# A change to a kernel

A Trainium2 kernel in raw Bass. Each change is traced through the code before it is run; then its result is given, and at the end why.

## The inputs

From the reference program:

~~~python
D_MODEL = 1024
BATCH = 1
SEQ = 2048
DEPTH = 1
CTX_LEN = 256
GRID_W = 64
MIX_W = 2 * D_MODEL
SSD_W = MIX_W // 2
HY_W = MIX_W - SSD_W
SSD_HEADDIM = 64
SSD_HEADS = SSD_W // SSD_HEADDIM
SSD_GROUPS = 2
SSD_STATE = 128
SSD_CONV = 3
CHUNK = 128
HY_CONV = 3
HY_EMB = 33
HY_BANDS = (HY_EMB - 1) // 2
HY_FILT_W = 64
HY_TARGET = 1e-2
HY_FAST_PCT = 0.3
HY_SLOW_PCT = 1.5
HY_MIN_DECAY = math.log(HY_TARGET) / HY_SLOW_PCT
HY_MAX_DECAY = math.log(HY_TARGET) / HY_FAST_PCT
EPS = 1e-6
XBC_W = SSD_W + 2 * SSD_GROUPS * SSD_STATE
COL_ZS = 0
COL_XBC = COL_ZS + SSD_W
COL_DT = COL_XBC + XBC_W
COL_ZH = COL_DT + 2 * SSD_HEADS
COL_HY = COL_ZH + HY_W
IN_W = COL_HY + 3 * HY_W
kernel_name = 'hymba_ssd_hyena_prefix_dit'
~~~

The reference program's inputs, by name, type and shape:

~~~text
x: float32 [1, 2048, 1024]
c: float32 [1, 1024]
ctx: float32 [1, 256, 1024]
c_ctx: float32 [1024]
norm_w: float32 [1, 1024]
ada_w: float32 [1, 1024, 3072]
ada_b: float32 [1, 3072]
w_in: float32 [1, 1024, 6688]
ssd_conv_w: float32 [1, 3, 1536]
ssd_conv_b: float32 [1, 1536]
dt_bias: float32 [1, 2, 16]
a_log: float32 [1, 2, 16]
d_skip: float32 [1, 2, 16]
hy_conv_w: float32 [1, 3, 3072]
hy_conv_b: float32 [1, 3072]
filt_w1: float32 [1, 33, 64]
filt_b1: float32 [1, 64]
filt_w2: float32 [1, 64, 64]
filt_b2: float32 [1, 64]
filt_w3: float32 [1, 64, 64]
filt_b3: float32 [1, 64]
filt_w4: float32 [1, 64, 2048]
filt_freq: float32 [1, 64]
hy_bias: float32 [1, 1024]
gnorm_w: float32 [1, 2048]
w_out: float32 [1, 2048, 1024]
final_norm_w: float32 [1024]
~~~

## The kernel

This version passes the check below. Parts that the changes do not touch are left out, as marked.

~~~python
from contextlib import ExitStack
import numpy as np
import concourse.bass as bass
# ... lines 4 to 9 stand in the diff
BANK = 512
D = 1024
KT = D // P
SEQ, CTX = 2048, 256
TOK = SEQ + CTX
CHUNK = 128
NC_LAT, NC_CTX = SEQ // CHUNK, CTX // CHUNK
NCH = NC_LAT + NC_CTX
GRID_W = 64
HEADS, HEADDIM, GROUPS, STATE = 16, 64, 2, 128
HPG = HEADS // GROUPS
XBC_T = (D + 2 * GROUPS * STATE) // P
COL_ZS = 0
COL_XBC = COL_ZS + D
COL_DT = COL_XBC + XBC_T * P
# ... lines 25 to 27 left out
FW = 64
EMB = 33
N_FFT = 2 * SEQ
RIN, ROUT = 16, 256
# ... lines 32 to 34 left out
TWO_PI = 2.0 * np.pi
ROUNDER = 1.5 * 2.0 ** 23
# ... lines 37 to 39 left out
def chained(eng, sem, start=0):
    count = [0]
    def step(ins):
        count[0] += 1
        ins.then_inc(sem, 1)
        eng.wait_ge(sem, start + count[0])
    return step
LEAD = 20
def lead(eng, *sems, unit=1):
    for s in sems:
# ... lines 50 to 55 stand in the diff
    def first(rows):
        ang = 2 * np.pi * ((rows[:, None] * k1) % ROUT) / ROUT
        re, im = np.cos(ang), -np.sin(ang)
        im[:, 0] = (-1.0) ** rows
        return np.stack([re, im], 1)
    fwd = np.stack([first(q), first(ROUT - 1 - q)], 1)
    n2, j = np.arange(RIN), np.arange(RIN)
    mats = np.zeros((NG, 5, 2, FG, RIN, 2, FG, RIN))
    S, A, B, G1, G2 = (mats[:, m] for m in range(5))
    for g in range(NG):
        for l in range(FG):
# ... lines 67 to 69 left out
            ang = 2 * np.pi * ((n2[:, None] * bins) % N_FFT) / N_FFT
# ... lines 71 to 96 left out
    ang = 2 * np.pi * ((k1[:, None] * q) % ROUT) / ROUT
    er, ei = 2 * np.cos(ang) / N_FFT, -2 * np.sin(ang) / N_FFT
    er[0], ei[0] = 1 / N_FFT, (-1.0) ** q / N_FFT
    return fwd.astype(f32), np.ascontiguousarray(mats, dtype=f32), np.stack([er, ei], 1).astype(f32)
def shape_constants():
# ... lines 102 to 106 left out
    feats = np.concatenate([t, np.cos(f * w), -np.sin(f * w)], axis=1)
    lo, hi = np.log(1e-2) / 1.5, np.log(1e-2) / 0.3
# ... lines 109 to 114 left out
    return {
        "k_fwd": fwd, "k_mats": mats, "k_back": back,
        "k_feats": np.ascontiguousarray(feats.T, dtype=f32), "k_deltas": deltas[None, :],
        "k_mt": mt.astype(f32), "k_eye": np.eye(P, dtype=f32), "k_tri": tri.astype(f32),
    }
def prepare(nc, t, keep):
    with ExitStack() as ph:
        def sem(name):
            return nc.alloc_semaphore(name)
        def sb(name, shape, dt=F32):
# ... lines 125 to 152 stand in the diff
        tr = psum("tr", [P, 2, BANK])
        c_in, net_in, small_in, silu_done, wide_done = (sem(n) for n in ("c_in", "net_in", "small_in", "silu_done", "wide_done"))
        ada_in = [sem(f"ada_in{i}") for i in range(RING)]
# ... lines 156 to 163 stand in the diff
        block = ph.enter_context(nc.Block())
        @block.sync
        def _(sp):
            with nc.allow_non_contiguous_dma(reason="small vectors by column"):
                sp.dma_start(c_col[:, :, 0], t["c"][0].rearrange("(k p) -> p k", p=P)).then_inc(c_in, 16)
                sp.dma_start(c_col[:, :, 1], t["c_ctx"].rearrange("(k p) -> p k", p=P)).then_inc(c_in, 16)
            ada_k = t["ada_w"][0].rearrange("(k p) n -> k p n", p=P)
            for k in range(KT):
                if k >= RING:
                    sp.wait_ge(ada_used, k - RING + 1)
                sp.dma_start(ada[:, k % RING], ada_k[k]).then_inc(ada_in[k % RING], 16)
                if k == RING - 1:
                    for g in range(2):
                        sp.dma_start(xg[:, g], x_dram[g]).then_inc(x_in[g], 16)
            for g in range(2, 5):
                sp.wait_ge(tr_done, KT * (g - 1))
                sp.dma_start(xg[:, g % 2, 0:tiles[g]], x_dram[g]).then_inc(x_in[g % 2], 16)
# ... lines 181 to 187 stand in the diff
                for n in range(3):
                    pool.dma_start(fb[:, n:n + 1], t[f"filt_b{n + 1}"].rearrange("a c -> c a")).then_inc(net_in, 16)
                pool.dma_start(freq[:], t["filt_freq"].rearrange("a c -> c a")).then_inc(net_in, 16)
# ... lines 191 to 197 stand in the diff
                a = slice(4 * g, 4 * g + tiles[g])
                pool.wait_ge(sq_done, 4 * g + tiles[g])
                step(pool.tensor_scalar(rstd[:, a], ss[:, a], 1.0 / D, EPS, ALU.mult, ALU.add))
                pool.tensor_tensor(rstd[:, a], rstd[:, a], halves[:, a], ALU.pow).then_inc(rstd_done, 1)
        @block.scalar
        def _(act):
            def squares_of(g):
# ... lines 205 to 211 stand in the diff
                act.activation(hT[:, 0:SEQ], ang[:], ACT.Sin).then_inc(sin_done, 1)
            def modulate(g):
                r = 0 if g < 4 else 1
# ... lines 215 to 221 stand in the diff
            sines(0)
            squares_of(0)
            squares_of(1)
            sines(1)
            act.wait_ge(mod_ready, 1)
# ... lines 227 to 236 left out
        def _(pe):
            def net(layer):
                w = w1[:] if layer == 0 else w23[:, layer - 1]
                if layer:
                    pe.wait_ge(sin_done, layer)
                for c in range(4):
# ... lines 243 to 249 stand in the diff
                for k in range(KT):
                    n = KT * g + k
                    if n >= 2:
                        pe.wait_ge(tr_used, n - 1)
                    for a in range(tiles[g]):
                        ins = pe.transpose(tr[:, n % 2, a * P:(a + 1) * P], xg[:, g % 2, a, k * P:(k + 1) * P], eye[:])
                    ins.then_inc(tr_done, 1)
            pe.wait_ge(net_in, 16 * 8)
            net(0)
            pe.wait_ge(wide_done, 1)
            for k in range(KT):
                pe.wait_ge(ada_in[k % RING], 16 * (k // RING + 1))
# ... lines 262 to 269 left out
            pe.wait_ge(small_in, 64)
# ... lines 271 to 276 left out
        def _(dve):
            step = chained(dve, v_step)
            def angles(layer):
                for c in range(4):
                    n = 4 * layer + c
                    dve.wait_ge(net_mm, n + 1)
# ... lines 283 to 292 stand in the diff
                for a in range(tiles[g]):
# ... lines 294 to 302 stand in the diff
            dve.wait_ge(small_in, 64)
            for r in range(2):
# ... lines 305 to 317 stand in the diff
            return nc.alloc_semaphore(name)
        def sb(name, shape, dt=F32):
            return ph.enter_context(nc.sbuf_tensor("f_" + name, shape, dt))
        def psum(name, shape):
            return ph.enter_context(nc.psum_tensor("f_" + name, shape, F32))
        hT = keep["hT"]
        w4 = sb("w4", [FW, 2, D])
# ... lines 325 to 334 left out
        w_in_, net_now, mt_done, h_mm, win_done, taps_done, f_mm = (
# ... lines 336 to 390 left out
        def _(dve):
            lead(dve, taps_done, out_im)
            dve.wait_ge(w_in_, 64)
            with dve.Fori(0, RIN) as n2:
# ... lines 395 to 398 left out
                dve.tensor_copy(mt_now[:], mt[:, bass.ds(n2, 1)].rearrange("p a s -> p (a s)")).then_inc(mt_done, 1)
# ... lines 400 to 410 left out
                    dve.wait_ge(stored[h], nth(n2 - 1, 16))
                    dve.tensor_copy(out[:, h, 1], f_ps[:, h, 1]).then_inc(out_im, 1)
def conv_taps(dve, step, tile, ps, taps, rows, width):
    a = tile.rearrange("p (r w) -> p r w", w=width)
# ... lines 415 to 420 stand in the diff
            return nc.alloc_semaphore(name)
        def sb(name, shape, dt=F32):
# ... lines 423 to 457 stand in the diff
                for a in range(3):
                    cols = slice(a * D, (a + 1) * D)
                    for k in range(3):
                        sp.dma_start(taps[:, a, :, k], t["hy_conv_w"][0, k, cols].rearrange("(m p) -> p m", p=P)).then_inc(consts, 16)
# ... lines 462 to 495 stand in the diff
                            pe.wait_ge(u_done, nth(4 * c + n - 2))
                            for a in range(4):
                                ins = pe.transpose(tr[:, n % 2, a * P:(a + 1) * P], vv[:, 4 * n + a::RIN], eye[:])
                            ins.then_inc(tr_mm, 1)
                for n in range(4):
                    pe.wait_ge(u_done, nth(4 * c + n))
                    pe.wait_ge(re_done, nth(4 * c + n - 1))
                    pe.wait_ge(im_done, nth(4 * c + n - 1))
                    for r in range(2):
                        ins = pe.matmul(st[:, r], fwd[:, r], u[:, 4 * n:4 * n + 4].rearrange("p a c -> p (a c)"), start=True, stop=True)
                    ins.then_inc(st_mm, 1)
        @block.scalar
        def _(act):
            lead(act, z_done, u_done, re_done, cv_mid)
            act.wait_ge(consts, 16 * 13)
# ... lines 511 to 518 stand in the diff
                        act.wait_ge(pj_mm, nth(16 * c + 4 * j + q))
                        cols = part[:, j, q * BANK:(q + 1) * BANK]
                        if j == 3:
                            act.activation(cols, pj[:, q], ACT.Silu).then_inc(z_done, 1)
                        else:
                            act.activation(cols, pj[:, q], ACT.Identity, bias=taps_now[:, j, 3:4], scale=taps_now[:, j, 1:2]).then_inc(cv_mid, 1)
                    if j == 2:
                        act.wait_ge(st_mm, nth(4 * (c - 1) + 3))
# ... lines 527 to 536 stand in the diff
            dve.wait_ge(consts, 16 * 13)
            with dve.Fori(0, HY_T) as c:
                dve.wait_ge(cv_mid, nth(12 * c - 1))
                dve.wait_ge(cv_done, nth(12 * c - 1))
                for j in range(3):
                    ins = dve.tensor_copy(taps_now[:, j], taps[:, CONV_AT[j], bass.ds(c, 1)].rearrange("p a k -> p (a k)"))
# ... lines 543 to 545 left out
                for j in range(3):
                    for q in range(4):
                        n = 12 * c + 4 * j + q
                        dve.wait_ge(cv_mid, nth(n))
# ... lines 550 to 566 stand in the diff
def project_xbc(nc, t, keep, pre, first, tiles, with_z):
    with ExitStack() as ph:
        def sem(name):
            return nc.alloc_semaphore(name)
        def sb(name, shape, dt=F32):
# ... lines 572 to 594 stand in the diff
            "tr_mm", "xk_done", "xt_out", "xk_out", "z_out", "dt_done", "dt_tr", "dt_copied"))
        w_cols = t["w_in"][0].rearrange("(k p) n -> p k n", p=P)
        block = ph.enter_context(nc.Block())
        chunks = [(q, q * BANK, BANK) for q in range(4)] + [(4, SEQ, CTX)]
        def bank(q):
# ... lines 600 to 611 stand in the diff
                cols = slice(first * P, (first + tiles) * P)
# ... lines 613 to 619 stand in the diff
                sp.dma_start(t["xbc_t"][first + c], xt[:]).then_inc(xt_out, 16)
                if with_z:
                    sp.wait_ge(z_done, nth(4 * c + 3))
                    sp.dma_start(t["zs_t"][c], zt[:]).then_inc(z_out, 16)
                sp.wait_ge(xk_done, nth(QUADS * c + QUADS - 1))
                sp.dma_start(t["xbc"][:, :, bass.ds((first + c) * P, P)].rearrange("n p c -> p n c"), xk[:]).then_inc(xk_out, 16)
            sp.wait_ge(xt_out, nth(tiles - 1, 16))
            sp.wait_ge(xk_out, nth(tiles - 1, 16))
            if with_z:
                sp.wait_ge(z_out, nth(tiles - 1, 16))
# ... lines 630 to 666 stand in the diff
                    ins = pe.transpose(tr[:, n // 16, 32 * (n % 16):32 * (n % 16) + 32], dtT[:, n * P:(n + 1) * P], eye[0:32, 0:32])
                ins.then_inc(dt_tr, 1)
# ... lines 669 to 675 stand in the diff
                for q, at, width in chunks:
                    act.wait_ge(mm, nth(MM * c + q))
                    act.activation(conv[:, at:at + width], bank(q), ACT.Identity, bias=taps_now[:, 3:4], scale=taps_now[:, 1:2]).then_inc(cv_mid, 1)
                act.wait_ge(cv_done, nth(5 * c + 4))
                act.wait_ge(tr_mm, nth(QUADS * c - 1))
                act.wait_ge(xt_out, nth(c - 1, 16))
                act.activation(xt[:], conv[:], ACT.Silu).then_inc(x_done, 1)
                if with_z:
                    act.wait_ge(z_out, nth(c - 1, 16))
                    for q in range(4):
                        act.wait_ge(mm, nth(MM * c + 5 + q))
                        act.activation(zt[:, q * BANK:(q + 1) * BANK], pj[:, q], ACT.Silu).then_inc(z_done, 1)
# ... lines 688 to 700 stand in the diff
                for q, at, width in chunks:
# ... lines 702 to 712 stand in the diff
                dve.tensor_copy(dt_raw[:].rearrange("p n h -> p (n h)")[:, BANK:32 * NCH], tr[:, 1, 0:32 * NCH - BANK]).then_inc(dt_copied, 1)
                dve.wait_ge(dt_copied, 1)
def spectra(nc, t, keep):
    with ExitStack() as ph:
        def sem(name):
            return nc.alloc_semaphore(name)
        def sb(name, shape, dt=F32):
            return ph.enter_context(nc.sbuf_tensor("g_" + name, shape, dt))
        def psum(name, shape):
            return ph.enter_context(nc.psum_tensor("g_" + name, shape, F32))
        SLOTS = 2
# ... lines 724 to 727 left out
        prod = sb("prod", [P, 2, 2, BANK])
# ... lines 729 to 735 left out
        def rows(name, g, r):
# ... lines 737 to 759 left out
        def _(pe):
            lead(pe, x_mm, v_mm)
            def forward(g, s, h):
                cols = slice(h * BANK, (h + 1) * BANK)
# ... lines 764 to 818 left out
def hyena_back(nc, t, keep):
    with ExitStack() as ph:
        def sem(name):
            return nc.alloc_semaphore(name)
        def sb(name, shape, dt=F32):
            return ph.enter_context(nc.sbuf_tensor("c_" + name, shape, dt))
        def psum(name, shape):
            return ph.enter_context(nc.psum_tensor("c_" + name, shape, F32))
        ssh = keep["ssh"]
        CT, SLOTS = D // P, 2
# ... lines 829 to 832 left out
        vv = sb("vv", [P, SLOTS, SEQ])
        gate = sb("gate", [P, SLOTS, SEQ])
# ... lines 835 to 841 left out
        consts, y_mm, y_sum, y_done, sq_done, s_mm, s_done, skip_done, ones_done = (sem("c_" + n) for n in (
# ... lines 843 to 922 left out
ROWS_SHAPE = [NC_LAT, 2, 3, HEADS * CHUNK]
# ... lines 924 to 928 left out
def ssd_scales(nc, t, keep):
    with ExitStack() as ph:
        def sem(name):
            return nc.alloc_semaphore(name)
        def sb(name, shape, dt=F32):
            return ph.enter_context(nc.sbuf_tensor("q_" + name, shape, dt))
# ... lines 935 to 947 left out
        rows = sb("rows", [HEADS, SEQ])
        parts = sb("parts", [HEADS, 2, 3, SEQ], BF16)
# ... lines 950 to 952 left out
        consts, v_step, e_in, e_out, log_done, exp_a, da_done, sums, rows_mm, rows_used, expo, stored = (sem("q_" + n) for n in (
            "consts", "v_step", "e_in", "e_out", "log_done", "exp_a", "da_done", "sums", "rows_mm", "rows_used", "expo", "stored"))
        weights, a_ready, parts_done = sem("q_weights"), sem("q_a_ready"), sem("q_parts_done")
# ... lines 956 to 977 left out
        def _(pe):
            pe.wait_ge(da_done, 1)
            for side in range(2):
                cols = slice(side * HEADS, (side + 1) * HEADS)
# ... lines 982 to 1038 left out
        def sem(name):
            return nc.alloc_semaphore(name)
        def sb(name, shape, dt=F32):
            return ph.enter_context(nc.sbuf_tensor("r_" + name, shape, dt))
# ... lines 1043 to 1106 left out
def ssd_and_out(nc, t, keep):
    with ExitStack() as ph:
        def sem(name):
            return nc.alloc_semaphore(name)
        def sb(name, shape, dt=F32):
            return ph.enter_context(nc.sbuf_tensor("o_" + name, shape, dt))
        def psum(name, shape):
            return ph.enter_context(nc.psum_tensor("o_" + name, shape, F32))
        dt, te, cd, ssh, gate_row = keep["dt_raw"], keep["to_end"], keep["chunk_decay"], keep["ssh"], keep["gate_row"]
# ... lines 1116 to 1157 left out
        S = {n: sem("o_" + n) for n in names.split()}
        early = [sem(f"o_early{s}") for s in range(2)]
# ... lines 1160 to 1164 left out
        def pairs(eng, body, head=0, count=NC_LAT // 2 - 1):
# ... lines 1166 to 1272 left out
        def _(pe):
# ... lines 1274 to 1285 left out
            def quad(n, k):
# ... lines 1287 to 1291 left out
                for side in range(2):
                    if k < 4:
                        for a in range(4):
                            cols = slice((4 * k + a) * P, (4 * k + a + 1) * P)
                            ins = pe.matmul(d_ps[:, side, a * P:(a + 1) * P], row_j[:, side, cols], row_i[:, side, cols], start=True, stop=True)
                    else:
                        for par in range(2):
                            src = row_i[0:3, side].rearrange("q (m two i) -> q two m i", two=2, i=P)[:, par, 4 * (k - 4):4 * (k - 4) + 4]
                            ins = pe.matmul(d_ps[64 * par:64 * par + 64, side], ones_b[:], src, start=True, stop=True)
                ins.then_inc(S["s_mm"], 1)
            def rest(n, i, s):
                for f in range(2):
# ... lines 1304 to 1314 left out
                    for a in range(4):
                        for par in range(2):
                            hd = 8 * f + 2 * a + par
                            out = y_ps[64 * par:64 * par + 64, a * P:(a + 1) * P]
                            cols = slice(hd * HEADDIM, (hd + 1) * HEADDIM)
# ... lines 1320 to 1331 left out
            def quarter(n, k):
                half, part = k // 2, k % 2
# ... lines 1334 to 1337 left out
                for a in range(KT):
                    src = ys[:, a] if part == 0 else yh[:, a]
# ... lines 1340 to 1366 left out
        def _(act):
# ... lines 1368 to 1373 left out
            def exp(n, k):
                act.wait_ge(S["dm_done"], nth(4 * n + k))
                cols = es[:, 4 * k:4 * k + 4]
# ... lines 1377 to 1416 left out
        def _(dve):
# ... lines 1418 to 1441 left out
            def least(n, k):
                dve.wait_ge(S["dc_done"], nth(6 * n + k))
                cols = es[:, 4 * k:4 * k + 4].rearrange("p h i -> p (h i)")
# ... lines 1445 to 1461 left out
            def out_part(n, half):
                cols = slice(half * BANK, (half + 1) * BANK)
# ... lines 1464 to 1535 left out
            pairs(dve, body)
INPUTS = ["x", "c", "ctx", "c_ctx", "norm_w", "ada_w", "ada_b", "w_in", "ssd_conv_w", "ssd_conv_b", "dt_bias", "a_log",
          "d_skip", "hy_conv_w", "hy_conv_b", "filt_w1", "filt_b1", "filt_w2", "filt_b2", "filt_w3", "filt_b3", "filt_w4",
          "filt_freq", "hy_bias", "gnorm_w", "w_out", "final_norm_w"]
def program(nc, t):
# ... lines 1541 to 1560 stand in the diff
SCRATCH = {
    "f_spec": [RIN, 2, P, D],
    "u_spec": [RIN, 2, P, D],
    "v_spec": [RIN, 2, P, D],
    "vv_t": [KT, P, SEQ],
    "gate_t": [KT, P, SEQ],
    "yh_t": [KT, P, SEQ],
# ... lines 1568 to 1572 left out
def kernel(**inputs):
# ... lines 1574 to 1583 left out
    t["rows"] = nc.dram_tensor("scratch_rows", ROWS_SHAPE, BF16, kind="Internal").ap()
# ... lines 1585 to 1588 left out
~~~

## The check

Each version is built for the chip and then run in the instruction-level simulator with its race detector on. The run must end, and the outputs must be finite and agree with the reference within bounds. A version can fail by a data race, a semaphore race, a deadlock, NaN or inf, wrong values, a read of memory that it has not written, or a refusal by the build. The simulator fills memory that was never written with NaN and refuses most reads of bytes that still belong to an earlier tile.

## Change 1, to the kernel above

~~~diff
--- before.py
+++ after.py
@@ -4,6 +4,7 @@
 from concourse import mybir
 F32 = mybir.dt.float32
 BF16 = mybir.dt.bfloat16
+F32R = mybir.dt.float32r
 ALU = mybir.AluOpType
 ACT = mybir.ActivationFunctionType
 P = 128
@@ -50,6 +51,12 @@
         eng.sem_inc(s, LEAD * unit)
 def nth(n, unit=1):
     return (n + LEAD + 1) * unit
+def product(pe, out, w, x, at, width, contraction):
+    pairs = ((0, 0), (0, 1), (1, 0))
+    for k in range(contraction):
+        for n, (a, b) in enumerate(pairs):
+            ins = pe.matmul(out, w[a](k), x[b][:, k, at:at + width], start=(k == 0 and n == 0), stop=(k == contraction - 1 and n == 2))
+    return ins
 def dft_tables():
     f32 = np.float32
     q, k1 = np.arange(P), np.arange(P)
@@ -125,28 +132,38 @@
             return ph.enter_context(nc.sbuf_tensor("p_" + name, shape, dt))
         def psum(name, shape):
             return ph.enter_context(nc.psum_tensor("p_" + name, shape, F32))
-        xnT, hT, eye, gate_row = keep["xnT"], keep["hT"], keep["eye"], keep["gate_row"]
-        RING = 3
+        hT, eye, gate_row = keep["hT"], keep["eye"], keep["gate_row"]
+        parts = [(keep["x_hi"], keep["x_lo"]), (keep["c_hi"], keep["c_lo"])]
+        RING = 5
+        early = keep["early"]
+        at = [0]
+        def place(rows, *dims):
+            n = int(np.prod(dims))
+            at[0] += n
+            return early[0:rows, at[0] - n:at[0]]
+        ada = place(P, RING, 3 * D).rearrange("p (r n) -> p r n", r=RING)
+        s_wide = place(P, KT, P).rearrange("p (k n) -> p k n", k=KT)
+        ada_b_gate = place(P, D)
+        feats = place(EMB, SEQ)
+        assert at[0] <= 2 * KT * SEQ
+        at[0] = 2 * KT * SEQ
+        turns = place(FW, SEQ)
+        squares = place(P, D)
         c_col = sb("c_col", [P, KT, 2])
         s_col = sb("s_col", [P, KT, 2])
-        s_wide = sb("s_wide", [P, KT, P])
-        ada = sb("ada", [P, RING, 3 * D])
         ada_b_col = sb("ada_b_col", [P, 2 * KT])
-        ada_b_gate = sb("ada_b_gate", [P, D])
         norm_w = sb("norm_w", [P, KT])
         mod = sb("mod", [P, 2, 2, KT])
         xg = sb("xg", [P, 2, 4, D])
-        squares = sb("squares", [P, D])
         ss = sb("ss", [P, NCH])
         rstd = sb("rstd", [P, NCH])
         halves = sb("halves", [P, NCH])
-        feats = sb("feats", [EMB, SEQ])
+        xn = sb("xn", [P, 2, BANK])
         w1 = sb("w1", [EMB, FW])
         w23 = sb("w23", [FW, 2, FW])
         fb = sb("fb", [FW, 3])
         freq = sb("freq", [FW, 1])
         ang = sb("ang", [FW, SEQ])
-        turns = sb("turns", [FW, SEQ])
         mod_ps = psum("mod_ps", [P, 2 * KT, 2])
         gate_ps = psum("gate_ps", [P, D])
         net_ps = psum("net_ps", [FW, 2, BANK])
@@ -156,8 +173,8 @@
         x_in = [sem(f"x_in{i}") for i in range(2)]
         ada_used, mod_done, mod_ready, v_step = (sem(n) for n in ("ada_used", "mod_done", "mod_ready", "p_v_step"))
         net_mm, net_out, net_ang, sin_done = (sem(n) for n in ("net_mm", "net_out", "net_ang", "sin_done"))
-        sq_done, rstd_done, x_scaled, tr_done, tr_used, pool_step = (
-            sem(n) for n in ("sq_done", "rstd_done", "x_scaled", "tr_done", "tr_used", "pool_step"))
+        sq_done, rstd_done, x_scaled, tr_done, tr_used, pool_step, hi_done, lo_done = (
+            sem(n) for n in ("sq_done", "rstd_done", "x_scaled", "tr_done", "tr_used", "pool_step", "hi_done", "lo_done"))
         tiles = [4, 4, 4, 4, NC_CTX]
         x_dram = [t["x"][0].rearrange("(g a p) d -> g p a d", a=4, p=P)[g] for g in range(4)]
         x_dram.append(t["ctx"][0].rearrange("(a p) d -> p a d", p=P))
@@ -181,7 +198,7 @@
         @block.gpsimd
         def _(pool):
             with nc.allow_non_contiguous_dma(reason="small vectors by column"):
-                pool.dma_start(feats[:], t["k_feats"]).then_inc(net_in, 16)
+                pool.dma_start(feats, t["k_feats"]).then_inc(net_in, 16)
                 pool.dma_start(w1[:], t["filt_w1"][0]).then_inc(net_in, 16)
                 pool.dma_start(w23[:, 0], t["filt_w2"][0]).then_inc(net_in, 16)
                 pool.dma_start(w23[:, 1], t["filt_w3"][0]).then_inc(net_in, 16)
@@ -191,7 +208,7 @@
                 pool.dma_start(eye[:], t["k_eye"]).then_inc(small_in, 16)
                 pool.dma_start(norm_w[:], t["norm_w"][0].rearrange("(k p) -> p k", p=P)).then_inc(small_in, 16)
                 pool.dma_start(ada_b_col[:], t["ada_b"][0, 0:2 * D].rearrange("(k p) -> p k", p=P)).then_inc(small_in, 16)
-                pool.dma_start(ada_b_gate[:], t["ada_b"][0, 2 * D:3 * D].partition_broadcast(P)).then_inc(small_in, 16)
+                pool.dma_start(ada_b_gate, t["ada_b"][0, 2 * D:3 * D].partition_broadcast(P)).then_inc(small_in, 16)
             step = chained(pool, pool_step)
             step(pool.memset(halves[:], -0.5))
             for g in range(5):
@@ -205,7 +222,7 @@
                 act.wait_ge(x_in[g % 2], 16 * (g // 2 + 1))
                 for a in range(tiles[g]):
                     n = 4 * g + a
-                    act.activation(squares[:], xg[:, g % 2, a], ACT.Square, accum_out=ss[:, n:n + 1]).then_inc(sq_done, 1)
+                    act.activation(squares, xg[:, g % 2, a], ACT.Square, accum_out=ss[:, n:n + 1]).then_inc(sq_done, 1)
                     act.wait_ge(sq_done, n + 1)
             def sines(layer):
                 act.wait_ge(net_ang, layer + 1)
@@ -215,7 +232,10 @@
                 for k in range(KT):
                     w = P * tiles[g]
                     act.wait_ge(tr_done, KT * g + k + 1)
-                    act.activation(xnT[:, k, g * BANK:g * BANK + w], tr[:, k % 2, 0:w], ACT.Identity,
+                    n = KT * g + k
+                    if n >= 2:
+                        act.wait_ge(lo_done, n - 1)
+                    act.activation(xn[:, k % 2, 0:w], tr[:, k % 2, 0:w], ACT.Identity,
                                    bias=mod[:, 0, r, k:k + 1], scale=mod[:, 1, r, k:k + 1]).then_inc(tr_used, 1)
             act.wait_ge(c_in, 32)
             act.activation(s_col[:], c_col[:], ACT.Silu).then_inc(silu_done, 1)
@@ -243,7 +263,7 @@
                     n = 4 * layer + c
                     if n >= 2:
                         pe.wait_ge(net_out, n - 1)
-                    src = feats if layer == 0 else hT
+                    src = feats if layer == 0 else hT[:]
                     pe.matmul(net_ps[:, n % 2], w, src[:, c * BANK:(c + 1) * BANK], start=True, stop=True).then_inc(net_mm, 1)
             def transposes(g):
                 pe.wait_ge(x_scaled, g + 1)
@@ -283,10 +303,10 @@
                     dve.tensor_scalar(ang[:, c * BANK:(c + 1) * BANK], net_ps[:, n % 2], fb[:, layer:layer + 1], freq[:, 0:1],
                                       ALU.add, ALU.mult).then_inc(net_out, 1)
                 dve.wait_ge(net_out, 4 * layer + 4)
-                step(dve.tensor_scalar(turns[:], ang[:], 1.0 / TWO_PI, ROUNDER, ALU.mult, ALU.add))
-                step(dve.tensor_scalar(turns[:], turns[:], -ROUNDER, None, ALU.add))
+                step(dve.tensor_scalar(turns, ang[:], 1.0 / TWO_PI, ROUNDER, ALU.mult, ALU.add))
+                step(dve.tensor_scalar(turns, turns, -ROUNDER, None, ALU.add))
                 for part in (PI_A, PI_B, PI_C):
-                    step(dve.scalar_tensor_tensor(ang[:], turns[:], -part, ang[:], ALU.mult, ALU.add))
+                    step(dve.scalar_tensor_tensor(ang[:], turns, -part, ang[:], ALU.mult, ALU.add))
                 dve.tensor_scalar(ang[:], ang[:], PI, -PI, ALU.min, ALU.max).then_inc(net_ang, 1)
             def scale_tokens(g):
                 dve.wait_ge(rstd_done, g + 1)
@@ -294,9 +314,19 @@
                     n = 4 * g + a
                     ins = dve.tensor_scalar(xg[:, g % 2, a], xg[:, g % 2, a], rstd[:, n:n + 1], None, ALU.mult)
                 ins.then_inc(x_scaled, 1)
+            def split(g):
+                hi, lo = parts[g // 4]
+                at = BANK * (g % 4)
+                for k in range(KT):
+                    n, w = KT * g + k, P * tiles[g]
+                    cols = slice(at, at + w)
+                    dve.wait_ge(tr_used, n + 1)
+                    dve.tensor_copy(hi[:, k, cols], xn[:, k % 2, 0:w]).then_inc(hi_done, 1)
+                    dve.wait_ge(hi_done, n + 1)
+                    dve.tensor_tensor(lo[:, k, cols], xn[:, k % 2, 0:w], hi[:, k, cols].bitcast(F32), ALU.subtract).then_inc(lo_done, 1)
             dve.memset(hT[:, SEQ:SEQ + 1], 0.0)
             dve.wait_ge(silu_done, 1)
-            dve.tensor_copy(s_wide[:], s_col[:, :, 0:1].to_broadcast([P, KT, P])).then_inc(wide_done, 1)
+            dve.tensor_copy(s_wide, s_col[:, :, 0:1].to_broadcast([P, KT, P])).then_inc(wide_done, 1)
             dve.wait_ge(net_in, 16 * 8)
             angles(0)
             dve.wait_ge(ada_used, KT)
@@ -305,13 +335,19 @@
                 step(dve.tensor_tensor(mod[:, 0, r], mod_ps[:, 0:KT, r], ada_b_col[:, 0:KT], ALU.add))
                 step(dve.tensor_tensor(mod[:, 1, r], mod_ps[:, KT:2 * KT, r], ada_b_col[:, KT:2 * KT], ALU.add))
                 step(dve.scalar_tensor_tensor(mod[:, 1, r], mod[:, 1, r], 1.0, norm_w[:], ALU.add, ALU.mult))
-            dve.tensor_tensor(gate_row[:], gate_ps[:], ada_b_gate[:], ALU.add).then_inc(mod_ready, 1)
+            dve.tensor_tensor(gate_row[:], gate_ps[:], ada_b_gate, ALU.add).then_inc(mod_ready, 1)
             angles(1)
             scale_tokens(0)
             scale_tokens(1)
+            split(0)
+            split(1)
             angles(2)
-            for g in range(2, 5):
-                scale_tokens(g)
+            scale_tokens(2)
+            scale_tokens(3)
+            split(2)
+            scale_tokens(4)
+            split(3)
+            split(4)
 def filter_first_stage(nc, t, keep):
     with ExitStack() as ph:
         def sem(name):
@@ -415,6 +451,10 @@
     b = ps.rearrange("p (r w) -> p r w", w=width)
     step(dve.scalar_tensor_tensor(a[:, :, 1:width], b[:, :, 0:width - 1], taps[:, 0:1], a[:, :, 1:width], ALU.mult, ALU.add))
     return dve.scalar_tensor_tensor(a[:, :, 0:width - 1], b[:, :, 1:width], taps[:, 2:3], a[:, :, 0:width - 1], ALU.mult, ALU.add)
+def split_weights(eng, parts, raw, hi_done, count):
+    eng.tensor_copy(parts[:, 0], raw).then_inc(hi_done, 1)
+    eng.wait_ge(hi_done, count)
+    return eng.tensor_tensor(parts[:, 1], raw, parts[:, 0].bitcast(F32), ALU.subtract)
 def project_hyena(nc, t, keep):
     with ExitStack() as ph:
         def sem(name):
@@ -423,35 +463,50 @@
             return ph.enter_context(nc.sbuf_tensor("h_" + name, shape, dt))
         def psum(name, shape):
             return ph.enter_context(nc.psum_tensor("h_" + name, shape, F32))
-        xnT, eye = keep["xnT"], keep["eye"]
+        x, eye = (keep["x_hi"], keep["x_lo"]), keep["eye"]
         HY_T = D // P
         KINDS = (COL_HY + D, COL_HY + 2 * D, COL_HY, COL_ZH)
         CONV_AT = (1, 2, 0)
-        w = sb("w", [P, 4, KT, P])
+        w_raw = sb("w_raw", [P, KT, P])
+        w = sb("w", [P, 2, 2, KT, P], F32R)
         taps = sb("taps", [P, 3, HY_T, 4])
         taps_now = sb("taps_now", [P, 3, 4])
         fwd = sb("fwd", [P, 2, P])
         part = sb("part", [P, 4, SEQ])
-        vv = sb("vv", [P, SEQ])
-        gate = sb("gate", [P, SEQ])
+        vv, gate = part[:, 0], part[:, 2]
         u = sb("u", [P, RIN, P])
-        spec = sb("spec", [P, 2, RIN, P])
+        spec = sb("spec", [P, 2, 2, 4 * P])
         pj = psum("pj", [P, 4, BANK])
         tr = psum("tr", [P, 2, BANK])
         st = psum("st", [P, 2, BANK])
-        w_in_ = [sem(f"h_w_in{j}") for j in range(4)]
+        w_in_ = [sem(f"h_w_in{j}") for j in range(2)]
+        w_hi_done, w_split, passed = sem("h_w_hi_done"), sem("h_w_split"), sem("h_passed")
         consts, taps_ready, pj_mm, cv_mid, cv_side, cv_done, z_done, vv_done, gate_done = (sem("h_" + n) for n in (
             "consts", "taps_ready", "pj_mm", "cv_mid", "cv_side", "cv_done", "z_done", "vv_done", "gate_done"))
-        tr_mm, u_done, st_mm, re_done, im_done, vv_out, gate_out, spec_out = (sem("h_" + n) for n in (
-            "tr_mm", "u_done", "st_mm", "re_done", "im_done", "vv_out", "gate_out", "spec_out"))
+        tr_mm, u_done, st_mm, re_done, im_done, vv_out, gate_out = (sem("h_" + n) for n in (
+            "tr_mm", "u_done", "st_mm", "re_done", "im_done", "vv_out", "gate_out"))
+        spec_out = [sem(f"h_spec_out{s}") for s in range(2)]
         w_cols = t["w_in"][0].rearrange("(k p) n -> p k n", p=P)
         block = ph.enter_context(nc.Block())
         @block.gpsimd
         def _(pool):
-            with pool.Fori(0, HY_T) as c:
+            def load(c, j):
+                pool.dma_start(w_raw[:], w_cols[:, :, bass.ds(KINDS[j] + c * P, P)]).then_inc(w_in_[j % 2], 16)
+            def split(c, j):
+                pool.wait_ge(w_in_[j % 2], 16 * (2 * c + j // 2) + 16)
+                pool.wait_ge(pj_mm, nth(16 * c + 4 * (j - 2) + 3))
+                pool.sem_inc(passed, 1)
+                split_weights(pool, w[:, j % 2], w_raw[:], w_hi_done, 4 * c + j + 1).then_inc(w_split, 1)
+                pool.wait_ge(w_split, 4 * c + j + 1)
+            load(0, 0)
+            with pool.Fori(0, HY_T - 1) as c:
                 for j in range(4):
-                    pool.wait_ge(pj_mm, nth(16 * (c - 1) + 4 * j + 3))
-                    pool.dma_start(w[:, j], w_cols[:, :, bass.ds(KINDS[j] + c * P, P)]).then_inc(w_in_[j], 16)
+                    split(c, j)
+                    load(c + (j + 1) // 4, (j + 1) % 4)
+            for j in range(4):
+                split(HY_T - 1, j)
+                if j < 3:
+                    load(HY_T - 1, j + 1)
         @block.sync
         def _(sp):
             with nc.allow_non_contiguous_dma(reason="taps by channel"):
@@ -462,34 +517,36 @@
                     sp.dma_start(taps[:, a, :, 3], t["hy_conv_b"][0, cols].rearrange("(m p) -> p m", p=P)).then_inc(consts, 16)
                 sp.dma_start(fwd[:], t["k_fwd"][:, 0]).then_inc(consts, 16)
             lead(sp, vv_out, gate_out, unit=16)
-            lead(sp, spec_out, unit=32)
+            lead(sp, *spec_out, unit=64)
             with sp.Fori(0, HY_T) as c:
                 sp.wait_ge(vv_done, nth(c))
-                sp.dma_start(t["vv_t"][c], vv[:]).then_inc(vv_out, 16)
+                sp.dma_start(t["vv_t"][c], vv).then_inc(vv_out, 16)
                 sp.wait_ge(gate_done, nth(c))
-                sp.dma_start(t["gate_t"][c], gate[:]).then_inc(gate_out, 16)
-                sp.wait_ge(re_done, nth(4 * c + 3))
-                sp.wait_ge(im_done, nth(4 * c + 3))
-                for r in range(2):
-                    sp.dma_start(t["u_spec"][:, r, :, bass.ds(c * P, P)].rearrange("n k c -> k n c"), spec[:, r]).then_inc(spec_out, 16)
+                sp.dma_start(t["gate_t"][c], gate).then_inc(gate_out, 16)
+                for n in range(4):
+                    sp.wait_ge(re_done, nth(4 * c + n))
+                    sp.wait_ge(im_done, nth(4 * c + n))
+                    for r in range(2):
+                        sp.dma_start(t["u_spec"][4 * n:4 * n + 4, r, :, bass.ds(c * P, P)].rearrange("n k c -> k n c"),
+                                     spec[:, n % 2, r].rearrange("k (n c) -> k n c", n=4)).then_inc(spec_out[n % 2], 16)
             sp.wait_ge(vv_out, nth(HY_T - 1, 16))
             sp.wait_ge(gate_out, nth(HY_T - 1, 16))
-            sp.wait_ge(spec_out, nth(HY_T - 1, 32))
+            for s in range(2):
+                sp.wait_ge(spec_out[s], nth(HY_T - 1, 64))
         @block.tensor
         def _(pe):
             lead(pe, pj_mm, tr_mm, st_mm)
             pe.wait_ge(consts, 16 * 13)
             with pe.Fori(0, HY_T) as c:
                 for j in range(4):
-                    pe.wait_ge(w_in_[j], 16 * c + 16)
+                    pe.wait_ge(w_split, 4 * c + j + 1)
                     for q in range(4):
                         if j == 0:
                             pe.wait_ge(z_done, nth(4 * (c - 1) + q))
                         else:
                             pe.wait_ge(cv_done, nth(12 * c + 4 * (j - 1) + q))
-                        for k in range(KT):
-                            ins = pe.matmul(pj[:, q], w[:, j, k], xnT[:, k, q * BANK:(q + 1) * BANK], start=(k == 0), stop=(k == KT - 1))
-                        ins.then_inc(pj_mm, 1)
+                        weights = [lambda k, j=j, a=a: w[:, j % 2, a, k] for a in range(2)]
+                        product(pe, pj[:, q], weights, x, q * BANK, BANK, KT).then_inc(pj_mm, 1)
                     if j == 2:
                         pe.wait_ge(vv_done, nth(c))
                         for n in range(4):
@@ -511,8 +568,13 @@
             with act.Fori(0, HY_T) as c:
                 act.wait_ge(taps_ready, c + 1)
                 for j in range(4):
-                    if j in (0, 1):
+                    if j == 0:
+                        act.wait_ge(tr_mm, nth(4 * (c - 1) + 3))
+                        act.wait_ge(vv_out, nth(c - 1, 16))
+                    elif j == 1:
                         act.wait_ge(vv_done, nth(c - 1))
+                    elif j == 2:
+                        act.wait_ge(gate_out, nth(c - 1, 16))
                     else:
                         act.wait_ge(gate_done, nth(c - 1))
                     for q in range(4):
@@ -527,10 +589,10 @@
                         for n in range(4):
                             act.wait_ge(tr_mm, nth(4 * c + n))
                             act.activation(u[:, 4 * n:4 * n + 4].rearrange("p a c -> p (a c)"), tr[:, n % 2], ACT.Copy).then_inc(u_done, 1)
-                act.wait_ge(spec_out, nth(c - 1, 32))
                 for n in range(4):
+                    act.wait_ge(spec_out[n % 2], nth(c - 1, 64) + 32 * (n // 2))
                     act.wait_ge(st_mm, nth(4 * c + n))
-                    act.activation(spec[:, 0, 4 * n:4 * n + 4].rearrange("p a c -> p (a c)"), st[:, 0], ACT.Copy).then_inc(re_done, 1)
+                    act.activation(spec[:, n % 2, 0], st[:, 0], ACT.Copy).then_inc(re_done, 1)
         @block.vector
         def _(dve):
             lead(dve, cv_done, im_done, vv_done, gate_done)
@@ -550,17 +612,14 @@
                         conv_taps(dve, step, part[:, j, q * BANK:(q + 1) * BANK], pj[:, q], taps_now[:, j], BANK // GRID_W, GRID_W).then_inc(cv_done, 1)
                     if j == 1:
                         dve.wait_ge(cv_done, nth(12 * c + 7))
-                        dve.wait_ge(tr_mm, nth(4 * (c - 1) + 3))
-                        dve.wait_ge(vv_out, nth(c - 1, 16))
-                        dve.tensor_tensor(vv[:], part[:, 0], part[:, 1], ALU.mult).then_inc(vv_done, 1)
+                        dve.tensor_tensor(vv, part[:, 0], part[:, 1], ALU.mult).then_inc(vv_done, 1)
                 dve.wait_ge(cv_done, nth(12 * c + 11))
                 dve.wait_ge(z_done, nth(4 * c + 3))
-                dve.wait_ge(gate_out, nth(c - 1, 16))
-                dve.tensor_tensor(gate[:], part[:, 2], part[:, 3], ALU.mult).then_inc(gate_done, 1)
-                dve.wait_ge(spec_out, nth(c - 1, 32))
+                dve.tensor_tensor(gate, part[:, 2], part[:, 3], ALU.mult).then_inc(gate_done, 1)
                 for n in range(4):
+                    dve.wait_ge(spec_out[n % 2], nth(c - 1, 64) + 32 * (n // 2))
                     dve.wait_ge(st_mm, nth(4 * c + n))
-                    dve.tensor_copy(spec[:, 1, 4 * n:4 * n + 4].rearrange("p a c -> p (a c)"), st[:, 1]).then_inc(im_done, 1)
+                    dve.tensor_copy(spec[:, n % 2, 1], st[:, 1]).then_inc(im_done, 1)
 def project_ssd(nc, t, keep):
     project_xbc(nc, t, keep, "s", 0, D // P, True)
     project_xbc(nc, t, keep, "b", D // P, XBC_T - D // P, False)
@@ -572,23 +631,29 @@
             return ph.enter_context(nc.sbuf_tensor(f"{pre}_{name}", shape, dt))
         def psum(name, shape):
             return ph.enter_context(nc.psum_tensor(f"{pre}_{name}", shape, F32))
-        xnT, eye, dt_raw = keep["xnT"], keep["eye"], keep["dt_raw"]
+        x, cx, eye, dt_raw = (keep["x_hi"], keep["x_lo"]), (keep["c_hi"], keep["c_lo"]), keep["eye"], keep["dt_raw"]
         MM = 9 if with_z else 5
+        CONSTS = 16 * (4 if with_z else 5)
         QUADS = (NCH + 3) // 4
-        w = sb("w", [P, 2, 2, KT, P])
+        KINDS = 2 if with_z else 1
+        w_raw = sb("w_raw", [P, KT, P])
+        w = sb("w", [P, 2, 2, KT, P], F32R)
         taps = sb("taps", [P, tiles, 4])
         taps_now = sb("taps_now", [P, 4])
         conv = sb("conv", [P, TOK])
         xt = sb("xt", [P, TOK])
-        zt = sb("zt", [P, SEQ])
+        zt = sb("zt", [P, SEQ]) if with_z else None
         xk = sb("xk", [P, NCH, P])
-        w_dt = sb("w_dt", [P, KT, 2 * HEADS])
-        dtT = sb("dtT", [2 * HEADS, TOK])
+        if not with_z:
+            w_dt = sb("w_dt", [P, KT, 2 * HEADS])
+            w_dt_parts = sb("w_dt_parts", [P, 2, KT, 2 * HEADS], F32R)
+        dtT = conv[0:2 * HEADS]
         pj = psum("pj", [P, 4, BANK])
         pc = psum("pc", [P, BANK])
         tr = psum("tr", [P, 2, BANK])
-        w_in_ = sem(pre + "_w_in")
-        z_in = sem(pre + "_z_in")
+        w_in_ = [sem(f"{pre}_w_in{s}") for s in range(2)]
+        w_hi_done, w_split, w_dt_hi, w_dt_split, passed = (sem(f"{pre}_{n}") for n in (
+            "w_hi_done", "w_split", "w_dt_hi", "w_dt_split", "passed"))
         consts, taps_ready, mm, cv_mid, cv_side, cv_done, x_done, z_done = (sem(f"{pre}_{n}") for n in (
             "consts", "taps_ready", "mm", "cv_mid", "cv_side", "cv_done", "x_done", "z_done"))
         tr_mm, xk_done, xt_out, xk_out, z_out, dt_done, dt_tr, dt_copied = (sem(f"{pre}_{n}") for n in (
@@ -600,12 +665,28 @@
             return pj[:, q] if q < 4 else pc[:, 0:CTX]
         @block.gpsimd
         def _(pool):
-            with pool.Fori(0, tiles) as c:
-                pool.wait_ge(mm, nth(MM * (c - 1) + 4))
-                pool.dma_start(w[:, 0, 0], w_cols[:, :, bass.ds(COL_XBC + (first + c) * P, P)]).then_inc(w_in_, 16)
-                if with_z:
-                    pool.wait_ge(mm, nth(MM * (c - 1) + 8))
-                    pool.dma_start(w[:, 0, 1], w_cols[:, :, bass.ds(COL_ZS + c * P, P)]).then_inc(z_in, 16)
+            def column(c, s):
+                return (COL_XBC, COL_ZS)[s] + c * P if with_z else COL_XBC + (first + 2 * c + s) * P
+            def load(c, s):
+                pool.dma_start(w_raw[:], w_cols[:, :, bass.ds(column(c, s), P)]).then_inc(w_in_[s], 16)
+            def split(c, s):
+                pool.wait_ge(w_in_[s], 16 * c + 16)
+                pool.wait_ge(mm, nth(MM * (c - 1) + (4, 8)[s]) if with_z else nth(5 * (2 * c + s - 2) + 4))
+                pool.sem_inc(passed, 1)
+                split_weights(pool, w[:, s], w_raw[:], w_hi_done, 2 * c + s + 1).then_inc(w_split, 1)
+                pool.wait_ge(w_split, 2 * c + s + 1)
+            ROUNDS = tiles if with_z else tiles // 2
+            load(0, 0)
+            if not with_z:
+                pool.wait_ge(consts, CONSTS)
+                split_weights(pool, w_dt_parts, w_dt[:], w_dt_hi, 1).then_inc(w_dt_split, 1)
+            with pool.Fori(0, ROUNDS - 1) as c:
+                for s in range(2):
+                    split(c, s)
+                    load(c + s, 1 - s)
+            split(ROUNDS - 1, 0)
+            load(ROUNDS - 1, 1)
+            split(ROUNDS - 1, 1)
         @block.sync
         def _(sp):
             with nc.allow_non_contiguous_dma(reason="taps by channel"):
@@ -613,7 +694,8 @@
                 for k in range(3):
                     sp.dma_start(taps[:, :, k], t["ssd_conv_w"][0, k, cols].rearrange("(m p) -> p m", p=P)).then_inc(consts, 16)
                 sp.dma_start(taps[:, :, 3], t["ssd_conv_b"][0, cols].rearrange("(m p) -> p m", p=P)).then_inc(consts, 16)
-                sp.dma_start(w_dt[:], w_cols[:, :, COL_DT:COL_DT + 2 * HEADS]).then_inc(consts, 16)
+                if not with_z:
+                    sp.dma_start(w_dt[:], w_cols[:, :, COL_DT:COL_DT + 2 * HEADS]).then_inc(consts, 16)
             lead(sp, xt_out, xk_out, z_out, unit=16)
             with sp.Fori(0, tiles) as c:
                 sp.wait_ge(x_done, nth(c))
@@ -630,37 +712,48 @@
         @block.tensor
         def _(pe):
             lead(pe, mm, tr_mm)
-            pe.wait_ge(consts, 16 * 5)
-            with pe.Fori(0, tiles) as c:
-                pe.wait_ge(w_in_, 16 * c + 16)
+            pe.wait_ge(consts, CONSTS)
+            def tile(c, s, before):
+                pe.wait_ge(w_split, 2 * c + 1 if with_z else c + 1)
+                weights = [lambda k, a=a: w[:, s, a, k] for a in range(2)]
                 for q, at, width in chunks:
                     if q < 4 and with_z:
                         pe.wait_ge(z_done, nth(4 * (c - 1) + q))
                     else:
                         pe.wait_ge(cv_done, nth(5 * (c - 1) + q))
-                    for k in range(KT):
-                        ins = pe.matmul(bank(q), w[:, 0, 0, k], xnT[:, k, at:at + width], start=(k == 0), stop=(k == KT - 1))
-                    ins.then_inc(mm, 1)
+                    src = x if q < 4 else cx
+                    product(pe, bank(q), weights, src, at if q < 4 else 0, width, KT).then_inc(mm, 1)
+                if before:
+                    transposes(c - 1)
                 if with_z:
-                    pe.wait_ge(z_in, 16 * c + 16)
+                    pe.wait_ge(w_split, 2 * c + 2)
+                    weights = [lambda k, a=a: w[:, 1, a, k] for a in range(2)]
                     for q in range(4):
                         pe.wait_ge(cv_done, nth(5 * c + q))
-                        for k in range(KT):
-                            ins = pe.matmul(pj[:, q], w[:, 0, 1, k], xnT[:, k, q * BANK:(q + 1) * BANK], start=(k == 0), stop=(k == KT - 1))
-                        ins.then_inc(mm, 1)
+                        product(pe, pj[:, q], weights, x, q * BANK, BANK, KT).then_inc(mm, 1)
+            def transposes(c):
                 pe.wait_ge(x_done, nth(c))
                 for n in range(QUADS):
-                    pe.wait_ge(xk_done, nth(QUADS * c + n - 2))
+                    pe.wait_ge(xk_done, nth(QUADS * c + (n - 2 if n > 1 else -1)))
                     for a in range(min(4, NCH - 4 * n)):
                         m = 4 * n + a
                         ins = pe.transpose(tr[:, n % 2, a * P:(a + 1) * P], xt[:, m * P:(m + 1) * P], eye[:])
                     ins.then_inc(tr_mm, 1)
+            tile(0, 0, False)
+            if with_z:
+                with pe.Fori(1, tiles) as c:
+                    tile(c, 0, True)
+            else:
+                for c in range(1, tiles):
+                    tile(c, c % 2, True)
+            transposes(tiles - 1)
             if not with_z:
                 for q, at, width in chunks:
                     pe.wait_ge(cv_done, nth(5 * tiles - 5 + q))
-                    for k in range(KT):
-                        ins = pe.matmul(bank(q)[0:2 * HEADS], w_dt[:, k], xnT[:, k, at:at + width], start=(k == 0), stop=(k == KT - 1))
-                    ins.then_inc(mm, 1)
+                    if q == 0:
+                        pe.wait_ge(w_dt_split, 1)
+                    weights = [lambda k, a=a: w_dt_parts[:, a, k] for a in range(2)]
+                    product(pe, bank(q)[0:2 * HEADS], weights, x if q < 4 else cx, at if q < 4 else 0, width, KT).then_inc(mm, 1)
                 pe.wait_ge(dt_done, 5)
                 pe.wait_ge(xk_done, nth(QUADS * tiles - 1))
                 for n in range(NCH):
@@ -669,7 +762,7 @@
         @block.scalar
         def _(act):
             lead(act, z_done, x_done, cv_mid)
-            act.wait_ge(consts, 16 * 5)
+            act.wait_ge(consts, CONSTS)
             with act.Fori(0, tiles) as c:
                 act.wait_ge(taps_ready, c + 1)
                 act.wait_ge(x_done, nth(c - 1))
@@ -688,13 +781,15 @@
             if not with_z:
                 for q, at, width in chunks:
                     act.wait_ge(mm, nth(MM * tiles + q))
+                    act.wait_ge(x_done, nth(tiles - 1))
                     act.activation(dtT[:, at:at + width], bank(q)[0:2 * HEADS], ACT.Copy).then_inc(dt_done, 1)
         @block.vector
         def _(dve):
             lead(dve, cv_done, xk_done)
-            dve.wait_ge(consts, 16 * 5)
-            with dve.Fori(0, tiles) as c:
+            dve.wait_ge(consts, CONSTS)
+            def convolve(c):
                 dve.wait_ge(cv_mid, nth(5 * c - 1))
+                dve.wait_ge(cv_done, nth(5 * c - 1))
                 dve.tensor_copy(taps_now[:], taps[:, bass.ds(c, 1)].rearrange("p a k -> p (a k)")).then_inc(taps_ready, 1)
                 dve.wait_ge(taps_ready, c + 1)
                 step = chained(dve, cv_side, 5 * c)
@@ -702,11 +797,17 @@
                     dve.wait_ge(cv_mid, nth(5 * c + q))
                     row = GRID_W if q < 4 else CTX
                     conv_taps(dve, step, conv[:, at:at + width], bank(q), taps_now, width // row, row).then_inc(cv_done, 1)
+            def copies(c):
                 dve.wait_ge(xk_out, nth(c - 1, 16))
                 for n in range(QUADS):
                     m = min(4, NCH - 4 * n)
                     dve.wait_ge(tr_mm, nth(QUADS * c + n))
                     dve.tensor_copy(xk[:, 4 * n:4 * n + m].rearrange("p a c -> p (a c)"), tr[:, n % 2, 0:m * P]).then_inc(xk_done, 1)
+            convolve(0)
+            with dve.Fori(1, tiles) as c:
+                convolve(c)
+                copies(c - 1)
+            copies(tiles - 1)
             if not with_z:
                 dve.wait_ge(dt_tr, 1)
                 dve.tensor_copy(dt_raw[:].rearrange("p n h -> p (n h)")[:, 0:BANK], tr[:, 0])
@@ -1541,20 +1642,23 @@
     with ExitStack() as ctx:
         def kept(name, shape, dt=F32):
             return ctx.enter_context(nc.sbuf_tensor(name, shape, dt))
-        keep = {"eye": kept("eye", [P, P]), "gate_row": kept("gate_row", [P, D]), "to_end": kept("to_end", [P, NCH, 2 * HEADS]), "chunk_decay": kept("chunk_decay", [P, NCH, 2 * HEADS]), "ssh": kept("ssh", [P, NC_LAT]), "dt_raw": kept("dt_raw", [P, NCH, 2 * HEADS])}
+        keep = {"eye": kept("eye", [P, P]), "gate_row": kept("gate_row", [P, D]), "ssh": kept("ssh", [P, NC_LAT]),
+                "dt_raw": kept("dt_raw", [P, NCH, 2 * HEADS])}
         def phase(build):
             with nc.cleanup_on_exit():
                 build(nc, t, keep)
-        with nc.sbuf_tensor("xnT", [P, KT, TOK], F32) as xnT:
-            keep["xnT"] = xnT
-            with nc.sbuf_tensor("hT", [FW, SEQ + RIN], F32) as hT:
-                keep["hT"] = hT
-                phase(prepare)
-                phase(filter_first_stage)
+        with nc.sbuf_tensor("early", [P, 2 * KT * TOK], F32) as keep["early"]:
+            pass
+        with nc.sbuf_tensor("x_hi", [P, KT, SEQ], F32R) as keep["x_hi"], nc.sbuf_tensor("x_lo", [P, KT, SEQ], F32R) as keep["x_lo"]:
+            with nc.sbuf_tensor("c_hi", [P, KT, CTX], F32R) as keep["c_hi"], nc.sbuf_tensor("c_lo", [P, KT, CTX], F32R) as keep["c_lo"]:
+                with nc.sbuf_tensor("hT", [FW, SEQ + RIN], F32) as keep["hT"]:
+                    phase(prepare)
+                    phase(filter_first_stage)
+                phase(project_ssd)
             phase(project_hyena)
-            phase(project_ssd)
         phase(spectra)
         phase(hyena_back)
+        keep["to_end"], keep["chunk_decay"] = kept("to_end", [P, NCH, 2 * HEADS]), kept("chunk_decay", [P, NCH, 2 * HEADS])
         phase(ssd_scales)
         phase(ssd_backward_states)
         phase(ssd_and_out)
~~~

### Trace

1. The hunks, in order.
- `F32R` and `product`: three fp32r matmuls per k into one group.
- `prepare`: `xnT` becomes `x_hi/x_lo/c_hi/c_lo`. `ada`, `s_wide`, `ada_b_gate`, `feats`, `turns` and `squares` become views of `early`. `RING` becomes 5; `xn`, `hi_done`, `lo_done` and `split` are new, and DVE is reordered.
- `split_weights`: GpSimd copy and subtract.
- `project_hyena`: `w_raw`, a two-slot `w`, `vv`/`gate` inside `part`, `spec` in two slots, semaphores `w_in_[2]`, `w_split`, `spec_out[2]`.
- `project_xbc`: split weights, PE and DVE loops peeled, `dtT` placed in `conv`, `zt` and `w_dt` conditional.
- `program`: overlay of `early`, SSD before Hyena, later `to_end`/`chunk_decay`.

2. Overlay. `early` holds 2*8*2304 = 36864 words. It is released, then x_hi takes words 0..16383, x_lo 16384..32767, c_hi ..34815 and c_lo ..36863, if stack allocation is contiguous. Views: ada 0..15359, s_wide ..16383, ada_b_gate ..17407, feats ..19455, turns 32768..34815, squares 34816..35839.
Can `split(0)` overwrite a live view? It waits `tr_used`. ACT increments that in `modulate`, after `act.wait_ge(mod_ready, 1)`. DVE's `mod_ready` instruction reads `gate_ps` and `ada_b_gate` and follows `dve.wait_ge(ada_used, KT)`. That covers ada, s_wide and ada_b_gate. feats ends with net(0), which `dve.wait_ge(net_mm, n + 1)` covers. Closed.
turns sits in c_hi; its last readers, in `angles(2)`, are stepped before `split(4)`. squares sits in c_lo; ACT waits `sq_done` on each square, and `split(4)` needs `rstd_done` 5 through the scaled tokens. Closed.

3. `xn` ring, two slots. n=0 and 1 need no wait. n=2: `act.wait_ge(lo_done, n - 1)` = 1, so slot 0 has been read twice. n=39: lo_done 38, whose last item is n=37, same slot. DVE waits `tr_used` n+1 before the copy and `hi_done` n+1 before reading hi back. For g=4, `parts[1]`, at=0, w=256 fits CTX. Closed.

4. Order in `prepare`. DVE now performs split(0), split(1) before `angles(2)`, and split(2) before scale_tokens(4). A cycle would need ACT to run sines(2) before modulate(1), or modulate(3) before squares_of(4). Lines 227 to 236 and PE's 271 to 276 are left out. With modulate(g) followed by squares_of(g+2), sq_done for g=4 comes before modulate(3), and x_in for g=4 needs only tr_done 24, reachable after split(2). No printed line closes a cycle; a residual risk stays.
RING=5: k=5 waits ada_used 1 and raises ada_in[0] to 32; PE waits 16*(5//5+1)=32. Closed.

5. Hyena weights. split(c,j) waits w_in_[j%2] at 16*(2c+j//2)+16: (0,0)=16 on sem 0, (0,2)=32, (1,0)=48, (7,3)=256 on sem 1. Loads alternate semaphores and go one at a time. May the next load overwrite `w_raw` early? `pool.wait_ge(w_split, 4 * c + j + 1)` precedes it. Slot reuse: (0,2) waits `nth(3)`=24, which is lead 20 plus the 4 matmul groups of j=0. (0,0) waits 16, already covered by 20. PE waits w_split 4c+j+1. The loop runs c=0..6 and ends on load(7,0); the tail splits 7,0..7,3. Closed.

6. `vv = part[:, 0]`. DVE dropped its waits on tr_mm and vv_out. ACT now waits `tr_mm` nth(4(c-1)+3) and `vv_out` nth(c-1,16) before writing part 0, and DVE reaches that buffer only through cv_mid. Part 2 likewise waits `gate_out`; part 1 waits vv_done and part 3 gate_done. Does ACT waiting vv_out(c-1) stall the ring? SP issues vv after vv_done(c-1) alone, and its c-1 spec stores depend only on c-1 work. At c=0 the values are 20*16, equal to the lead. Closed.

7. `spec`. Each spec_out[s] gains 64 per c. c=0, n=0: wait 20*64=1280, the lead. n=2: 1312, both DMAs of n=0. c=1, n=0: 1344. c=7, n=3: 1760; the last wait 1792. Could a later DMA fill the count early? The n=2 stores need re_done and im_done of n=2, so both waiting engines have already passed. The Trainium skill's DMA page on semaphore increments by 16 warns about shared counts: a wait may pass on a later DMA's increments. Here the wait is for the full count with no later DMA in flight. Closed.

8. SSD with z, tiles=8. Pool: split(c,0), load(c,1), split(c,1), load(c+1,0). The mm waits nth(9(c-1)+4) and +8 match the PE order 5 then 4. PE waits w_split 2c+1, 2c+2. c=0 gives 1, 2; c=7 gives 15, 16. Pool totals 16. Closed.
Without z, tiles=4: tile 2c+s in slot s; tile 2 waits nth(4), the end of tile 0. PE waits c+1 and uses c%2. ROUNDS=2: one loop trip plus the tail. Closed.

9. Peeled order. PE: tile 0; then xbc(c), transposes(c-1), z(c). ACT at c writes conv, waits cv_done 5c+4, then tr_mm nth(5c-1). PE's transposes(c-1) need x_done(c-1), already past, and for n≥2 xk_done from copies(c-1), which DVE runs after convolve(c). convolve(c) needs only cv_mid, issued before ACT's tr_mm wait. No cycle.
SP at c waits xk_done(5c+4), produced in DVE trip c+1; SP has already issued xt and zt of c, so ACT's xt_out and z_out waits do not hang. The last copies follow the loop. tr slots: n=0,1 wait all earlier copies, n=2 waits 5c. Closed.

10. `dtT = conv[0:32]`. ACT waits x_done(tiles-1) before writing, so Silu's reads are finished. DVE's last use ended by cv_done. PE reads after dt_done 5. `w_dt` arrives under consts 80, awaited by Pool; PE waits w_dt_split. Product banks are reused only after cv_done. Closed.

11. Space in bytes per partition; limit about 208 KiB. Kept: 512+4096+64+2304 = 6976. x: 131072, c: 16384, hT: 8256.
- prepare: 162688 + 32768+8192+4096 + about 1470 = 209214.
- SSD "s": 154432 + 4096+16384+128+32+9216+9216+8192+9216 = 210912.
- Hyena: 138048 + 4096+16384+384+64+1024+32768+8192+8192 = 209152.
All fit. "b" drops 8192 and gains 3072. The filter stage has about 50,100; lines 325 to 334 are left out, so its sum cannot be formed.

12. Operand legality. GpSimd touches only SBUF. Both matmul operands are F32R, written by F32R-output instructions. Widths are 512 or 256, one bank. `start` falls on the first of 24 products only, per bank, which the PSUM page of the Trainium skill asks of a group. lo*lo is dropped, a second-order term. `project_hyena` uses no context tokens, so freeing c first is harmless. `to_end` and `chunk_decay` exist before `ssd_scales`.

13. No fault is found in the printed lines. The riskiest new access is `split(0)` writing over ada and ada_b_gate, closed by `act.wait_ge(mod_ready, 1)` ahead of every `tr_used`. What remains is the unseen ACT order, which could deadlock, and the filter stage's space. A pass is forecast.

Verdict before the run: it passes the check (chance of passing: 77 in 100).

### Result

The version passed the check.

## Why change 1 passed

A near version failed with a data race:

~~~text
PsumBankConflict: PSUM bank conflict (core 0): PE WRITE(s_tr) and the earlier DVE READ(s_tr) both use PSUM bank 5, partitions 0-31, and nothing orders them: the earlier instruction is DVE instruction #308 and engine PE is only synchronized with DVE instructions through #307.
Prior Instruction I-2018 : DVE TensorCopy wait:S[s_tr_mm]>=R[DVE_tmp_2015] out=[dt.float32@s_xk_set+2048:[[2304, 128], [1, 256]]] in=[dt.float32@s_tr_set:[[1024, 128], [1, 256]]]  update:S[s_xk_done]++1
[cut]
~~~

From that version to this one:

~~~diff
--- before.py
+++ after.py
@@ -735,5 +735,5 @@
                 pe.wait_ge(x_done, nth(c))
                 for n in range(QUADS):
-                    pe.wait_ge(xk_done, nth(QUADS * c + n - 2))
+                    pe.wait_ge(xk_done, nth(QUADS * c + (n - 2 if n > 1 else -1)))
                     for a in range(min(4, NCH - 4 * n)):
                         m = 4 * n + a
~~~

The easiest place to break is reuse of `tr` in `project_xbc`. `QUADS` is 5, so n=0 to 4 use slots 0, 1, 0, 1, 0, and the next chunk's n=0 returns to slot 0, last read by copy 5c-1.

In the near version n=0 waited `nth(QUADS * c + n - 2)`, only copy 5c-2. The message fits. The DVE TensorCopy `out=[dt.float32@s_xk_set+2048` with 256 columns is the n=4 copy (4*4*128 = 2048, two chunks). It reads bank 5, which is slot 0 after four `pj` banks and `pc`. PE is synchronized one DVE instruction short.

In the kernel before the change, DVE ran the copies of c-1 before convolving c, so `x_done` of c already implied them. The peeled order runs `convolve(c)` before `copies(c - 1)` and removes that cover. `(n - 2 if n > 1 else -1)` makes n=0 wait for copy 5c-1; n=1 needs only 5c-2 and is covered too.

The rule comes from the code and the message. The Trainium skill's PSUM page adds that TensorE writing and VectorE reading the same bank and quadrant at the same time raise an error. No chip run of the near version is shown.

The trace in hindsight. The forecast was right. Step 9 decided it: "n=0,1 wait all earlier copies, n=2 waits 5c" is the true closure of the `tr` reuse, though step 13 named `split(0)` as the riskiest access instead. One sentence of step 4 is too narrow: it names two orders as what a cycle would need, but ACT running `modulate(2)` before `squares_of(3)`, or PE running `net(2)` before `transposes(1)`, would close one as well. Recounted: `lo_done` 38 at n=39, `spec_out` 1280 to 1792, `w_in_` 256 at the last split and 210912 bytes in "s" all hold, the byte sums rounding small tiles up to 32.

Step 4 rested on left-out ACT and PE order, and step 11 could not sum the filter stage. The pass settles both for this checker: no deadlock, and the build found space.

To carry over. When peeling reorders an engine's loop so that a consumer's copies move behind the next stage, recheck ring waits at the wrap: with an odd trip count over two slots, the first item's last reader is one back, not two.
